# A change to a kernel

A Trainium2 kernel in raw Bass. Each change is traced through the code before it is run; then its result is given, and at the end why.

## The inputs

From the reference program:

~~~python
D_MODEL = 1024
BATCH = 1
SEQ = 256
DEPTH = 2
CHUNK = 64
Q_BLOCK = 128
N_MEM = 256
H_A = 4
DQK_A = 64
DV_A = 2 * DQK_A
H_B = 4
DH_B = 64
LEFT_CHUNKS = 8
REL_MAX = 128
H_C = 4
DH_C = 64
H_IDX = 8
D_IDX = 64
TOPK_MAX = 256
D_MIX = H_A * DV_A + H_B * DH_B + H_C * DH_C
SPLITS = (H_A * 2 * DQK_A, H_A * 2 * DQK_A, H_A * DV_A,
          H_B * DH_B, H_B * DH_B, H_B * DH_B,
          H_C * DH_C, H_C * DH_C, H_C * DH_C,
          H_IDX * D_IDX, D_IDX, H_IDX)
N_IN = sum(SPLITS)
H_X = 4
DH_X = D_MODEL // H_X
D_FF = 2816
N_EXPERTS = 8
TOP_K = 2
D_FF_E = 3584
ALPHA = (2.0 * DEPTH) ** 0.25
BETA = (8.0 * DEPTH) ** -0.25
LN_EPS = 1e-5
RMS_EPS = 1e-6
NEG_INF = -1e30
kernel_name = "hybrid_chunk_causal_diff_band_dsa_moe_encoder"
_drawn_inputs = setup_inputs
def setup_inputs(seed: int = 0) -> dict:
    key = jax.random.key(seed)
    ks = jax.random.split(key, 27)
    def nrm(k, shape, scale):
        return jax.random.normal(k, shape, jnp.float32) * scale
    n_dense = (DEPTH + 1) // 2
    n_moe = DEPTH // 2
    return {
        'x': nrm(ks[0], (BATCH, SEQ, D_MODEL), 1.0),
        'mem': nrm(ks[1], (BATCH, N_MEM, D_MODEL), 1.0),
        'w_in': nrm(ks[2], (DEPTH, D_MODEL, N_IN), D_MODEL ** -0.5),
        'lam_q1': nrm(ks[3], (DEPTH, DQK_A), 0.1),
        'lam_k1': nrm(ks[4], (DEPTH, DQK_A), 0.1),
        'lam_q2': nrm(ks[5], (DEPTH, DQK_A), 0.1),
        'lam_k2': nrm(ks[6], (DEPTH, DQK_A), 0.1),
        'diff_norm_g': 1.0 + nrm(ks[7], (DEPTH, DV_A), 0.02),
        'rel_bias': nrm(ks[8], (DEPTH, H_B, 2 * REL_MAX + 1), 0.1),
        'w_out': nrm(ks[9], (DEPTH, D_MIX, D_MODEL), D_MIX ** -0.5 * BETA),
        'ln1_g': 1.0 + nrm(ks[10], (DEPTH, D_MODEL), 0.02),
        'ln1_b': nrm(ks[11], (DEPTH, D_MODEL), 0.02),
        'xattn_wq': nrm(ks[12], (DEPTH, D_MODEL, D_MODEL), D_MODEL ** -0.5),
        'xattn_wk': nrm(ks[13], (DEPTH, D_MODEL, D_MODEL), D_MODEL ** -0.5),
        'xattn_wv': nrm(ks[14], (DEPTH, D_MODEL, D_MODEL), D_MODEL ** -0.5),
        'xattn_wo': nrm(ks[15], (DEPTH, D_MODEL, D_MODEL), D_MODEL ** -0.5 * BETA),
        'ln2_g': 1.0 + nrm(ks[16], (DEPTH, D_MODEL), 0.02),
        'ln2_b': nrm(ks[17], (DEPTH, D_MODEL), 0.02),
        'ffn_w1': nrm(ks[18], (n_dense, D_MODEL, D_FF), D_MODEL ** -0.5),
        'ffn_w3': nrm(ks[19], (n_dense, D_MODEL, D_FF), D_MODEL ** -0.5),
        'ffn_w2': nrm(ks[20], (n_dense, D_FF, D_MODEL), D_FF ** -0.5 * BETA),
        'moe_router': nrm(ks[21], (n_moe, D_MODEL, N_EXPERTS), D_MODEL ** -0.5),
        'moe_w1': nrm(ks[22], (n_moe, N_EXPERTS, D_MODEL, D_FF_E), D_MODEL ** -0.5),
        'moe_w3': nrm(ks[23], (n_moe, N_EXPERTS, D_MODEL, D_FF_E), D_MODEL ** -0.5),
        'moe_w2': nrm(ks[24], (n_moe, N_EXPERTS, D_FF_E, D_MODEL), D_FF_E ** -0.5 * BETA),
        'ln3_g': 1.0 + nrm(ks[25], (DEPTH, D_MODEL), 0.02),
        'ln3_b': nrm(ks[26], (DEPTH, D_MODEL), 0.02),
    }
def setup_inputs(seed=0):
    import zlib
    import numpy as np
    out = dict(_drawn_inputs(seed))
    spreads = {}
    factors = {'diff_norm_g': 5.533, 'rel_bias': 7.602}
    for name, (base, spread) in spreads.items():
        noise = np.random.default_rng([zlib.crc32(name.encode()), seed]).standard_normal(out[name].shape)
        drawn = base * np.exp(spread * noise) if base else spread * noise
        out[name] = __import__('jax').numpy.asarray(drawn.astype(out[name].dtype))
    for name, factor in factors.items():
        out[name] = (out[name] * factor).astype(out[name].dtype)
    return out
~~~

## The kernel

This version passes the check below. Parts that the changes do not touch are left out, as marked.

~~~python
import math
from contextlib import ExitStack
import numpy as np
import concourse.bass as bass
from concourse import mybir
P = 128
F32 = mybir.dt.float32
F32R = mybir.dt.float32r
BF16 = mybir.dt.bfloat16
I32 = mybir.dt.int32
ALU = mybir.AluOpType
ACT = mybir.ActivationFunctionType
# ... lines 13 to 28 left out
    def __init__(self, sem, per_layer, step=1):
        self.sem, self.per_layer, self.step = sem, per_layer, step
# ... lines 31 to 36 left out
        self.eng, self.sem, self.n = eng, sem, 0
# ... lines 38 to 110 left out
at = PLAN.index(("tile", "KX3", "a"))
PLANS[0] = [x for x in PLANS[0][:at] + PLANS[0][at + 1:at + 5] + PLANS[0][at:at + 1] + PLANS[0][at + 5:]]
INNER = [("ahead", "KX2", "a")]
STEPS_DONE = [(x, layer) for plan, layer in ((PLANS[0], 0), (INNER, 0), (PLANS[1], 1)) for x in plan]
TILES = [(x[1], layer + (x[0] == "ahead")) for x, layer in STEPS_DONE if x[0] in ("tile", "ahead", "sums")]
TILE_NO = {tile: i for i, tile in enumerate(TILES)}
FOUR = {"OA0": 4, "OA1": 5, "TC1": 4, "YA1": 4, "TX2": 4, "HX2": 4, "HT2": 4, "HF2": 4,
        "TC2": 5, "YB1": 5, "TX3": 5, "HX3": 5, "HT3": 5, "HF3": 5}
BANK = {}
for tile in TILES:
    if tile in (("HT2", 0), ("HT3", 0)):
        BANK[tile] = 5 if tile[0] == "HT2" else 0
    elif tile[0] in FOUR and tile not in (("HF2", 1), ("HF3", 1)):
        BANK[tile] = FOUR[tile[0]]
    else:
        BANK[tile] = 6 + sum(b >= 6 for b in BANK.values()) % 2
EARLIER = {tile: [t for t in TILES[:i] if BANK[t] == BANK[tile]][-1:] for i, tile in enumerate(TILES)}
LAST = {x[1]: "v" if x[2] == "s" else x[2] for x in PLAN + PLANS[1] if x[0] == "tile"}
TAKEN_NO = {tile: sum(LAST[t[0]] == LAST[tile[0]] for t in TILES[:i + 1]) for i, tile in enumerate(TILES)}
# ... lines 130 to 136 left out
SLOTS = 3
def through(group):
    return GROUPS.index("C0" if group == "B0" else group) + 1
def hybrid_encoder(nc, x, mem, w_in, lam_q1, lam_k1, lam_q2, lam_k2, diff_norm_g, rel_bias, w_out,
                   ln1_g, ln1_b, xattn_wq, xattn_wk, xattn_wv, xattn_wo, ln2_g, ln2_b,
                   ffn_w1, ffn_w3, ffn_w2, moe_router, moe_w1, moe_w3, moe_w2, ln3_g, ln3_b, out):
    _, SEQ, D = x.shape
    N_MEM = mem.shape[1]
    DEPTH = w_in.shape[0]
    N_IN = w_in.shape[2]
    D_FF = ffn_w1.shape[2]
    N_EXPERTS, D_FF_E = moe_w1.shape[1], moe_w1.shape[3]
    KT = D // P
    TB = SEQ // P
    ALPHA = (2.0 * DEPTH) ** 0.25
    assert (SEQ, N_MEM, D, TB, KT, DEPTH) == (256, 256, 1024, 2, 8, 2)
# ... lines 153 to 170 left out
    PAIRS = D_FF // (2 * P)
    assert PAIRS % 2 == 1 and PAIRS * 2 * P == D_FF
    FFN = len(PIECES[0])
    INSIDE = FFN + 3 * PAIRS - 1
    FFN_LAST = INSIDE + len(PIECES[1])
    BEGINS = [0, INSIDE, FFN_LAST + 1]
    PIECE_NO = {piece: begin + i for begin, part in zip(BEGINS, PIECES) for i, piece in enumerate(part)}
# ... lines 178 to 180 left out
    REFILL = {(ends(name, layer) if (name, layer) != ("KX2", 1) else name, layer): g
              for (name, layer), g in PIECE_NO.items()}
    ALL = BEGINS[2] + len(PIECES[2])
    EXTRA = (2 * SEQ - 1) // (P + 1)
    assert EXTRA == 3 and TB == 2
    with ExitStack() as ctx:
        def sb(name, shape, dt=F32):
            return ctx.enter_context(nc.sbuf_tensor(name, shape, dt))
        def sem(name):
            return ctx.enter_context(nc.semaphore(name))
        PS = ctx.enter_context(nc.psum_tensor("PS", [P, 8, 512], F32))
        floats = {}
        arena_at = 0
        for name, n in (("RAW", SLOTS * PIECE), ("SPH", SLOTS * PIECE), ("SPL", SLOTS * PIECE),
                        ("QK", M_ALL * SEQ), ("VN", TB * D), ("KX", KT * N_MEM), ("VX", TB * D),
                        ("XTH", KT * SEQ), ("XTL", KT * SEQ), ("YMH", KT * N_MEM), ("YML", KT * N_MEM),
                        ("E", 3072), ("PT", 3072), ("H", TB * D),
# ... lines 198 to 203 left out
        def over(name, shape, dt=F32, region=None, at=0):
            return nc.alloc_sbuf_tensor_at(name, shape, dt, offset=arena_base + 4 * (floats[region or name] + at))
        RAW = over("RAW", [P, SLOTS * PIECE])
        SPH = over("SPH", [P, SLOTS * PIECE], F32R)
        SPL = over("SPL", [P, SLOTS * PIECE], F32R)
        QK = over("QK", [P, M_ALL, SEQ])
        H = over("H", [P, TB, D])
        N = sb("N", [P, TB, D])
        VN = over("VN", [P, TB, D])
        KX = over("KX", [P, KT, N_MEM])
        VX = over("VX", [P, TB, D])
        XTH = over("XTH", [P, KT, SEQ], F32R)
        XTL = over("XTL", [P, KT, SEQ], F32R)
        YMH = over("YMH", [P, KT, N_MEM], F32R)
        YML = over("YML", [P, KT, N_MEM], F32R)
        E = over("E", [P, 3072])
        PT = over("PT", [P, 3072])
        WI = sb("WI", [P, TB, H_IDX])
        GB = sb("GB", [P, 2, D])
        gb_at = nc.sbuf_base - 4 * 2 * D
        HK = over("HK", [P, 2, H_B, P])
# ... lines 225 to 248 left out
        wi_turned = PT[:, 0:SEQ]
# ... lines 250 to 257 left out
        EV = {
            "A0": E[:, 0:1024].rearrange("p (h k) -> p h k", k=P),
            "A1": E[:, 1024:3072].rearrange("p (h k) -> p h k", k=2 * P),
            "B0": E[:, 0:512].rearrange("p (h k) -> p h k", k=P),
            "C0": E[:, 512:1024].rearrange("p (h k) -> p h k", k=P),
            "B1": E[:, 1024:2048].rearrange("p (h k) -> p h k", k=2 * P),
            "C1": E[:, 2048:3072].rearrange("p (h k) -> p h k", k=2 * P),
            "X0": E[:, 0:1024].rearrange("p (h k) -> p h k", k=2 * P),
            "X1": E[:, 1024:2048].rearrange("p (h k) -> p h k", k=2 * P),
        }
        DOT = {1: E[:, 1024:3072].rearrange("p (h k) -> p h k", k=2 * P),
               0: E[:, 0:1024].rearrange("p (h k) -> p h k", k=P)}
# ... lines 270 to 293 left out
        def tile_bank(name, layer):
            return PS[:, BANK[name, layer], :]
# ... lines 296 to 304 left out
        S3H = {"a": SPH[:, second_free], "b": over("S3bh", [P, PIECE], F32R, "E")[:]}
        S3L = {"a": SPL[:, second_free], "b": over("S3bl", [P, PIECE], F32R, "PT", 1024)[:]}
        S2H = {"a": over("S2ah", [P, PIECE], F32R, "H")[:], "b": over("S2bh", [P, PIECE], F32R, "E", PIECE)[:]}
# ... lines 308 to 311 left out
        XGH = over("XGH", [P, KT, PAIR * P], F32R, "XTH")
        XGL = over("XGL", [P, KT, PAIR * P], F32R, "XTL")
# ... lines 314 to 317 left out
        LASTH, LASTL = [over(f"LAST{x}", [P, FE], F32R, f"XT{x}")[:] for x in "HL"]
        small_at = turned_at + 2 * FE
        small = over("small", [P, 2 * FE], F32, "RAW", small_at)
        SIL, HID = small[:, 0:FE], small[:, FE:2 * FE]
        ONES = over("ONES", [P, TB, PAIR * P], F32, "RAW", PIECE)
        ONET = over("ONET", [P, PAIR, TB, P], F32R, "RAW", small_at + 2 * FE)
        YH = over("YH", [P, HALF], F32R, "RAW", small_at + 2 * FE + PAIR * TB * P)[:]
        YL = over("YL", [P, HALF], F32R, "RAW", small_at + 2 * FE + PAIR * TB * P + HALF)[:]
# ... lines 326 to 331 stand in the diff
        iota_s = sb("iota_s", [P, 2 * P])
        before = sb("before", [P, P])
        ones = sb("ones", [P, P])
        router = sb("router", [P, KT, N_EXPERTS])
        logit = over("logit", [P, TB, 16], F32, "RAW", tables_at)
        best = over("best", [P, TB, 8], F32, "RAW", tables_at + 32)
# ... lines 338 to 401 left out
        rows_done = Signal(sem("rows_done"), 2)
        acc_ready = Signal(sem("acc_ready"), 16)
        sum_done = Signal(sem("sum_done"), 12)
        var_ready = Signal(sem("var_ready"), 8)
        rstd_ready = Signal(sem("rstd_ready"), 8)
        norm_done = Signal(sem("norm_done"), 6)
# ... lines 408 to 413 stand in the diff
        ffn_lo = sem("ffn_lo")
        ffn_down = sem("ffn_down")
        ffn_first_rows = sem("ffn_first_rows")
        def by_place(name):
            return {c: sem(f"{name}_{c}") for c in "ab"}
        loaded1, loaded3, loaded2 = by_place("loaded1"), by_place("loaded3"), by_place("loaded2")
# ... lines 420 to 474 left out
        def used(eng, g):
# ... lines 476 to 482 left out
            p, part = (g - FFN + 1) // 3, (g - FFN + 1) % 3
            if g == FFN_LAST:
                eng.wait_ge(ffn_down, PAIRS)
            elif g == FFN:
                eng.wait_ge(ffn_g, 1)
            elif g == FFN + 1:
                eng.wait_ge(ffn_u, 1)
            elif part == 0:
                eng.wait_ge(ffn_g, p + 1)
            elif part == 1:
                eng.wait_ge(ffn_down, p)
            else:
                eng.wait_ge(ffn_u, p + 1)
# ... lines 496 to 509 left out
        def _(sp):
            for b in range(TB):
                sp.dma_start(N[:, b, :], x[0, b * P:(b + 1) * P, :]).then_inc(s_x, 16)
            def small_rows():
                for b in range(TB):
                    sp.dma_start(E[:, b * D:(b + 1) * D], mem[0, b * P:(b + 1) * P, :]).then_inc(s_mem, 16)
                sp.wait_ge(rows_blank, 1)
                for i, (gg, bb) in enumerate([(ln3_g, ln3_b), (ln1_g, ln1_b), (ln2_g, ln2_b)]):
                    r = i * 2 * KT
                    first, layers = (KT, 1) if i == 0 else (0, DEPTH)
                    for rows, src in ((rows_g, gg), (rows_b, bb)):
                        sp.dma_start(rows[r + first:r + 2 * KT, :],
# ... lines 522 to 525 left out
            def layer_pieces(part):
# ... lines 527 to 530 left out
                for name, layer in PIECES[part]:
# ... lines 532 to 691 left out
        def _(pe):
            mm = pe.matmul
            def turn(dst, src, n=P):
                return pe.transpose(dst, src, iden[0:n, 0:n])
            def mm3(dst, wh, wl, xh, xl, start, stop):
                mm(dst, wh, xh, start=start, stop=False)
                mm(dst, wh, xl, start=False, stop=False)
                return mm(dst, wl, xh, start=False, stop=stop)
# ... lines 700 to 723 left out
            def taken(name, layer):
                who = LAST[name]
                pe.wait_ge(tile_taken[who], TAKEN_NO[name, layer])
# ... lines 727 to 750 left out
            def fold():
                pe.wait_ge(fold_ready, 1)
                mm(PS[:, 5, 64:64 + 2 * N_EXPERTS], ones[:], folds[:], start=True, stop=True).then_inc(fold_made, 1)
# ... lines 754 to 767 left out
            def project_small(g, layer):
                bank = begin("KI", layer)
                WH, WL = [w[:, 0:KT * P].rearrange("p (t n) -> p t n", t=KT) for w in parts(g)]
# ... lines 771 to 782 left out
            def project_turned(name, g, XH, XL, layer):
                bank = begin(name, layer)
                WH, WL = [by_tiles(w) for w in parts(g)]
# ... lines 786 to 794 left out
            def rows_product(dsts, g, XH, XL):
                WH, WL = [by_tiles(w) for w in parts(g)]
# ... lines 797 to 806 left out
            def accumulate(name, layer):
# ... lines 808 to 810 left out
                WH, WL = [by_half(w) for w in parts(PIECE_NO[name, layer])]
                first = j % 2 * (KT // 2)
# ... lines 813 to 902 left out
            def scores_x(b, layer):
                if b == 0:
                    taken(ends("KX3", layer), layer)
                group_free(f"X{b}", layer)
                for h in range(H_X):
                    if b == 0:
                        taken(f"QX{h}", layer)
                    for c in range(2):
                        last = mm(score(f"X{b}", h), QK[:, 2 * h + c, b * P:(b + 1) * P], KX[:, 2 * h + c, :],
# ... lines 912 to 926 left out
            def values_a(b, layer):
# ... lines 928 to 931 left out
                for name in ["VA0", "VA1"] + halves:
                    taken(name, layer)
                for h in range(H_A):
                    for k, part in enumerate(halves):
                        last = mm(bank[:, h * P:(h + 1) * P], PTV[part][:, h, :], VN[:, k, h * P:(h + 1) * P],
                                  start=(k == 0), stop=(k == len(halves) - 1))
                ready(last)
            def values_bc(b, layer):
                bank = begin(f"OBC{b}", layer)
                for name in ["VC"] + (["TB0", "TC0"] if b == 0 else ["TB1", "TB2", "TC1", "TC2"]):
                    taken(name, layer)
                for g, off in (("B", 512), ("C", 768)):
                    halves = [f"T{g}0"] if b == 0 else [f"T{g}1", f"T{g}2"]
                    for h in range(4):
                        c = off - 512 + h * 64
                        for k, part in enumerate(halves):
                            last = mm(bank[:, c:c + 64], PTV[part][:, h, :],
# ... lines 949 to 951 left out
            def values_x(h, layer):
                if h == 0:
                    for name in ("TX2", "TX3", "VX2", "VX3"):
                        taken(name, layer)
                bank = begin(f"OX{h}", layer)
                for c in range(2):
                    for k in range(2):
                        last = mm(bank[:, c * SEQ:(c + 1) * SEQ], VX[:, k, (2 * h + c) * P:(2 * h + c + 1) * P],
# ... lines 960 to 968 left out
            def tile(name, layer):
# ... lines 970 to 982 left out
                elif kind in ("QI", "QA", "KA", "QB", "KB", "QC", "KC", "QX"):
                    project_turned(name, g, XTH, XTL, layer)
                elif kind == "VX":
                    project_rows(name, g, YMH, YML, layer)
                elif kind[0] == "V":
                    project_rows(name, g, XTH, XTL, layer)
# ... lines 989 to 1001 left out
            def body(layer):
                pe.wait_ge(ffn_hidden, layer * PAIRS)
# ... lines 1004 to 1020 left out
            def feed_forward():
                FIRST_FFN = FFN
                def up(slot, split, bank, signal, first=False):
                    pe.wait_ge(lo_done, split)
                    r = slice(slot * PIECE, (slot + 1) * PIECE)
                    WH, WL = by_tiles(SPH[:, r]), by_tiles(SPL[:, r])
                    for m in range(2):
                        c = slice(m * P, (m + 1) * P)
# ... lines 1029 to 1036 stand in the diff
                    pe.wait_ge(ffn_lo, made_)
                    r = slice(slot * PIECE, (slot + 1) * PIECE)
                    WH, WL = by_rows(SPH[:, r]), by_rows(SPL[:, r])
                    for b in range(TB):
                        for f in range(2):
                            for half in range(2):
                                c = slice(half * HALF, (half + 1) * HALF)
                                q = slice(b * P, (b + 1) * P)
                                last = mm3(PS[:, 2 * half + b, :], FHH[:, f, q], FHL[:, f, q], WH[:, f, c],
                                           WL[:, f, c], first and f == 0, final and f == 1)
                        if final and b == 0:
# ... lines 1048 to 1067 stand in the diff
            def mixture():
                pe.wait_ge(chosen_done, 1)
                mm(PS[:, 5, 0:8], before[:], chosen[:, 0, :], start=True, stop=True)
                mm(PS[:, 5, 8:16], before[:], chosen[:, 1, :], start=True, stop=False)
                mm(PS[:, 5, 8:16], ones[:], chosen[:, 0, :], start=False, stop=True).then_inc(rank_ready, 1)
                mm(PS[:, 1, 0:8], ones[:], chosen[:, 0, :], start=True, stop=False)
                mm(PS[:, 1, 0:8], ones[:], chosen[:, 1, :], start=False, stop=True).then_inc(count_ready, 1)
                pe.wait_ge(rank_done, 1)
                pe.wait_ge(rows_hi, TB)
                def gather(m, part, k, width=PAIR * P):
                    rows = HRH if part == 0 else HRL
                    if part == 0:
                        pe.wait_ge(one_done, m + 1)
                        after(pe, silu_done, k)
                    for q, bank in enumerate(GATHER_BANKS):
                        if part == 1:
                            pe.wait_ge(gather_hi, m * 4 + (q + 1))
                        for t in range(2):
                            c = slice((2 * q + t) * P, (2 * q + t + 1) * P)
                            for b in range(TB):
                                last = mm(PS[:, bank, t * 2 * P:t * 2 * P + width], rows[:, b, c], ONE[:, b, 0:width],
                                          start=(b == 0), stop=(b == 1))
                        last.then_inc(gather_ready, 1)
                def up(c, which, k, x, fresh_lo=None):
                    after(pe, (lo1 if which == 0 else lo3)[c], k + 1)
                    if c == "a":
                        after(pe, silu_done if which == 0 else hidden_done, k)
                    WH, WL = (S1H, S1L) if which == 0 else (S3H, S3L)
                    WH, WL = [w[c].rearrange("p (t n) -> p t n", t=KT // 2) for w in (WH, WL)]
                    dst = PS[:, 2 + 2 * which, :]
                    ts = range(KT // 2) if c == "a" else range(KT // 2, KT)
                    s = slice(x * P, (x + 1) * P)
                    for i, t in enumerate(ts):
                        mm(dst, XGH[:, t, s], WH[:, i, :], start=(t == 0), stop=False)
                        mm(dst, XGH[:, t, s], WL[:, i, :], start=False, stop=False)
                    if fresh_lo is not None:
                        pe.wait_ge(gather_lo, fresh_lo)
                    for i, t in enumerate(ts):
                        last = mm(dst, XGL[:, t, s], WH[:, i, :], start=False, stop=(t == KT - 1))
                    last.then_inc((g_ready if which == 0 else u_ready)[c], 1)
# ... lines 1108 to 1113 left out
                def last_down(k, n):
                    after(pe, turned_done, k + 1)
                    for half in range(2):
                        q = slice(half * HALF, (half + 1) * HALF)
                        for c in "ab":
                            if half == 0:
                                after(pe, lo2[c], k + 1)
                            WH, WL = by_rows(S1H[c]), by_rows(S1L[c])
                            for f in range(2):
                                r = slice((f if c == "a" else 2 + f) * P, (f + 1 if c == "a" else 3 + f) * P)
                                last = mm3(PS[:, half, :], LASTH[:, r], LASTL[:, r], WH[:, f, q], WL[:, f, q],
                                           False, c == "b" and f == 1)
                        last.then_inc(w2_used["ab"[half]], 1)
                def down(c, k, n, first, final, earlier=True):
                    after(pe, lo2[c], k + 1)
                    if c == "a":
                        after(pe, turned_done, k + 1)
                        if first and earlier:
                            pe.wait_ge(y_lo, n * 2)
                    WH, WL = by_rows(S2H[c]), by_rows(S2L[c])
                    for f in range(2):
                        block = f if c == "a" else 2 + f
                        r = slice(block * P, (block + 1) * P)
                        for half in range(2):
                            q = slice(half * HALF, (half + 1) * HALF)
                            last = mm3(PS[:, half, :], HTH[:, r], HTL[:, r], WH[:, f, q], WL[:, f, q],
                                       first and block == 0, final and block == 3)
                    last.then_inc(w2_used[c], 1)
                def scatter(n, m, x, i, last_step=False):
# ... lines 1143 to 1149 left out
                    for k, part in enumerate(y_parts(half, last_step)):
                        last = mm(scatter_bank(i, last_step), ONET[:, x, b, :], part, start=(k == 0), stop=(k == 1))
# ... lines 1152 to 1160 left out
                def expert(n, m, x, earlier, next_gather=None, besides=None, final=False):
# ... lines 1162 to 1166 left out
                    up("a", 0, k0, x, m * 4 + 4 if x == 0 else None)
                    if earlier:
                        turn_hidden(k0 - 1)
                    up("b", 0, k0, x)
                    up("a", 1, k0, x)
                    up("b", 1, k0, x)
# ... lines 1173 to 1176 left out
                    up("a", 0, k, x)
                    turn_hidden(k - 1)
                    up("b", 0, k, x)
# ... lines 1180 to 1182 left out
                    up("a", 1, k, x)
                    up("b", 1, k, x)
# ... lines 1185 to 1288 left out
        def _(act):
            a = nc.scalar
            act.sem_inc(silu_done, 1)
            def high(dst, src):
                return a.activation(dst, src, ACT.Copy)
            def split(g):
                act.wait_ge(raw_loaded[g % SLOTS], 16 * (g // SLOTS + 1))
                if g >= SLOTS:
                    used(act, g - SLOTS)
                if is_small(g):
                    for dst, src in zip(small_places(SPH, g), small_raw(g)):
                        last = high(dst, src)
                else:
                    last = high(cut(SPH, g), cut(RAW, g))
                last.then_inc(hi_done, 1)
            split(0)
# ... lines 1305 to 1318 left out
            def turned(kind, layer):
                def affine(k):
                    name = f"{kind}{k}"
                    act.wait_ge(tile_ready, TILE_NO[name, layer] + 1)
                    for t in range(2):
                        last = a.activation(TURN[k][:, t * SEQ:(t + 1) * SEQ],
                                            tile_bank(name, layer)[:, t * SEQ:(t + 1) * SEQ],
# ... lines 1326 to 1339 left out
            def take(name, layer):
# ... lines 1341 to 1346 left out
                a.activation(dst, src, ACT.Copy).then_inc(tile_taken["a"], 1)
            def take_high(name, layer):
                act.wait_ge(tile_ready, TILE_NO[name, layer] + 1)
                dst, _, src = split_places(name, layer)
                if name[:2] == "YA":
                    last = a.activation(dst, src, ACT.Copy, scale=gain[:, bass.ds(layer, 1)])
                else:
                    last = a.activation(dst, src, ACT.Copy)
                last.then_inc(part_hi.sem, 1)
            def exps(group, layer):
                i = GROUPS.index(group)
# ... lines 1358 to 1371 left out
            def body(layer):
                for step in PLANS[layer]:
                    kind, name = step[0], step[1]
                    piece = (f"{name}{step[2]}", layer) if kind == "acc" else (name, layer + (kind == "ahead"))
                    if piece in PIECE_NO:
                        g = PIECE_NO[piece] + SLOTS - 1
                        if g < ALL:
                            split(g)
                    if kind == "tile":
                        if name[:2] in NORM_ROW:
                            if name == "HT0" and layer == 0:
                                first_rows()
                                split(1)
# ... lines 1385 to 1407 left out
                    elif kind == "sums" and LAST[name] == "a":
                        act.wait_ge(tile_ready, TILE_NO[name, layer] + 1)
                        a.activation(TURN[int(name[2])], tile_bank(name, layer), ACT.Copy).then_inc(tile_taken["a"], 1)
            def feed_forward():
                def split_ring(slot, loads, held, uses):
                    act.wait_ge(raw_loaded[slot], loads)
                    act.wait_ge(held, uses)
# ... lines 1415 to 1443 stand in the diff
                split(BEGINS[2] + 1)
            def mixture():
                def split2(c, k, last_step=False):
                    act.wait_ge(loaded2[c], (k + 1) * 16)
                    if last_step:
# ... lines 1449 to 1464 left out
                def silu(k):
                    after(act, g_ready["b"], k + 1)
                    after(act, hidden_done, k)
                    a.activation(SIL, PS[:, 2, :], ACT.Silu).then_inc(silu_done, 1)
# ... lines 1469 to 1515 left out
                def pair(p, first=False, final=False, besides=None):
                    expert(p * PAIR, p, 0, not first)
# ... lines 1518 to 1521 left out
                for b in range(TB):
                    last = a.activation(N[:, b, :], H[:, b, :], ACT.Copy, scale=ALPHA)
                last.then_inc(total_begun, 1)
                act.wait_ge(total_begun, 1)
                pair(0, first=True)
# ... lines 1527 to 1548 left out
        def _(dve):
# ... lines 1550 to 1558 left out
            def split(g):
                dve.wait_ge(hi_done, g + 1)
                if is_small(g):
                    for dst, src, hi in zip(small_places(SPL, g), small_raw(g), small_places(SPH, g)):
                        last = low(dst, src, hi)
                else:
                    last = low(cut(SPL, g), cut(RAW, g), cut(SPH, g))
                last.then_inc(lo_done, 1)
# ... lines 1567 to 1575 left out
            def first_rows():
                for k in range(KT // 2):
                    part_hi.wait(dve, 0, PARTED.index(f"HT{k}") + 1)
# ... lines 1579 to 1583 left out
            def tables():
# ... lines 1585 to 1603 left out
                v.tensor_scalar(tail[:, P:2 * P], maskI[t8, 0:P], PT[t8, 2 * P + R - 1:2 * P + R], None,
                                ALU.add).then_inc(tail_done, 1)
# ... lines 1606 to 1617 left out
            def turned(kind, layer):
# ... lines 1619 to 1627 left out
                def split_rows(k):
                    name = f"{kind}{k}"
                    part_hi.wait(dve, layer, PARTED.index(name) + 1)
# ... lines 1631 to 1651 left out
            def take_low(name, layer):
                part_hi.wait(dve, layer, PARTED.index(name) + 1)
# ... lines 1654 to 1691 left out
            def maxima(group, layer):
# ... lines 1693 to 1699 left out
                v.tensor_scalar(nmx[:, i, 0:n], mx[:, i, 0:n], -(SCALE_X if group[0] == "X" else SCALE), None,
                                ALU.mult).then_inc(max_done.sem, 1)
# ... lines 1702 to 1718 left out
            def rows_a(b, layer):
# ... lines 1720 to 1724 left out
                v.tensor_tensor(rows, heads(tile_bank(name, layer)), r0, ALU.mult).then_inc(tile_taken["v"], 1)
# ... lines 1726 to 1752 left out
            def variance(o, b):
                o.link(v.bn_aggr(mv[:, b, :], st[:, b].rearrange("p c s -> p (c s)")))
                v.tensor_scalar(var[:, b:b + 1], mv[:, b, 1:2], LN_EPS, None, ALU.add).then_inc(var_ready.sem, 1)
# ... lines 1756 to 1759 left out
            def normalise(z, b, which, layer):
                rstd_ready.wait(dve, layer, 3 + 2 * which + b)
                v.tensor_scalar(N[:, b, :], z[:, b, :], mv[:, b, 0:1], rstd[:, b:b + 1], ALU.subtract, ALU.mult
                                ).then_inc(norm_done.sem, 1)
            def residual_sum(half, b, first, layer):
                z = H[:, b, half * HALF:(half + 1) * HALF]
                v.scalar_tensor_tensor(out=z, in0=z, scalar=ALPHA, in1=PS[:, 2 * half + b, :], op0=ALU.mult,
                                       op1=ALU.add).then_inc(sum_done.sem, 1)
            def residual_rows(o, which, layer):
                norm_done.wait(dve, layer, 2 * which + 2)
                gb_loaded.wait(dve, layer, which + 1)
                for b in range(TB):
                    o.link(v.tensor_tensor(H[:, b, :], N[:, b, :], GB[:, 0, :], ALU.mult))
                o.link(v.tensor_tensor(H[:, 0, :], H[:, 0, :], GB[:, 1, :], ALU.add))
                v.tensor_tensor(H[:, 1, :], H[:, 1, :], GB[:, 1, :], ALU.add).then_inc(resid_done.sem, 1)
# ... lines 1775 to 1785 left out
            def scaled_rows(b):
                o.link(v.scalar_tensor_tensor(out=N[:, b, :], in0=H[:, b, :], scalar=mv[:, b, 0:1], in1=GB[:, 0, :],
                                              op0=ALU.subtract, op1=ALU.mult))
# ... lines 1789 to 1792 left out
            def normalise_probs(b, layer):
# ... lines 1794 to 1796 left out
                v.tensor_tensor(EV[group], EV[group], r, ALU.mult).then_inc(probs_ready.sem, 1)
# ... lines 1798 to 1803 left out
            def body(layer):
                for step in PLANS[layer]:
                    kind, name = step[0], step[1]
                    piece = (f"{name}{step[2]}", layer) if kind == "acc" else (name, layer + (kind == "ahead"))
                    if piece in REFILL:
                        g = REFILL[piece] + SLOTS - 1
                        if g < ALL:
                            split(g)
                    if kind == "tile":
                        if name[:2] in NORM_ROW:
                            if name == "HT0" and layer == 0:
                                first_rows()
                                split(1)
# ... lines 1817 to 1861 left out
                    elif kind == "fold" and name == 0:
                        dve.wait_ge(s_router, 16)
                        for dst, columns in ((shift, LB), (router, LG)):
                            by_expert = columns[:, 5, :].rearrange("p (t u) -> p t u", u=1).to_broadcast([P, KT, N_EXPERTS])
                            o.link(v.tensor_tensor(dst[:], router[:], by_expert, ALU.mult))
                        v.tensor_reduce(folds[:, 0:N_EXPERTS], router[:].rearrange("p t e -> p e t"), AX, ALU.add)
                        v.tensor_reduce(folds[:, N_EXPERTS:], shift[:].rearrange("p t e -> p e t"), AX, ALU.add
                                        ).then_inc(fold_ready, 1)
                    elif kind == "sums":
                        if name == "HF1":
                            dve.wait_ge(fold_made, 1)
                            o.link(v.tensor_scalar(folded[:, 0:N_EXPERTS], PS[:, 5, 64:72], -1.0, None, ALU.mult))
# ... lines 1874 to 1878 left out
                            scaled_rows(1)
                    elif kind == "residual":
                        residual_rows(o, name, layer)
            def feed_forward(layer):
                o = Order(dve, order_ffn)
                def split_ring(slot, made_):
# ... lines 1885 to 1908 stand in the diff
                split(BEGINS[2])
                for b in range(TB):
                    if b == 0:
                        dve.wait_ge(ffn_first_rows, 1)
                    else:
                        dve.wait_ge(ffn_down, PAIRS)
# ... lines 1915 to 1921 left out
                split(BEGINS[2] + 1)
            def mixture(layer):
                o = Order(dve, order_moe)
                def split2(c, k, last_step=False):
                    dve.wait_ge(hi2[c], k + 1)
                    WH, WL = (S1H, S1L) if last_step else (S2H, S2L)
                    low(WL[c], R2[c][:], WH[c]).then_inc(lo2[c], 1)
                EIGHT = slice(0, N_EXPERTS)
                for b in range(TB):
                    dve.wait_ge(router_ready, b + 1)
                    o.link(v.scalar_tensor_tensor(out=gtmp[:, b, :], in0=folded[:, EIGHT], scalar=mv[:, b, 0:1],
                                                  in1=PS[:, 4 + b, EIGHT], op0=ALU.mult, op1=ALU.add))
                    rstd_ready.wait(dve, layer, 5 + b)
                    o.link(v.scalar_tensor_tensor(out=logit[:, b, EIGHT], in0=gtmp[:, b, :], scalar=rstd[:, b:b + 1],
                                                  in1=folded[:, N_EXPERTS:], op0=ALU.mult, op1=ALU.add))
# ... lines 1937 to 1946 left out
                def gates():
                    dve.wait_ge(exp2_done, 1)
                    o.link(v.tensor_scalar(gw[:, :, 2:3], gw[:, :, 1:2], 1.0, None, ALU.add))
                    o.link(v.reciprocal(gw[:, :, 2:3], gw[:, :, 2:3]))
                    o.link(v.tensor_tensor(gw[:, :, 3:4], gw[:, :, 1:2], gw[:, :, 2:3], ALU.mult))
                    for b in range(TB):
                        o.link(v.tensor_tensor(gate[:, b, :], chosen[:, b, :], gtmp[:, b, :], ALU.subtract))
                        o.link(v.tensor_scalar(gtmp[:, b, :], gtmp[:, b, :], gw[:, b, 2:3], None, ALU.mult))
                        o.link(v.scalar_tensor_tensor(out=gate[:, b, :], in0=gate[:, b, :], scalar=gw[:, b, 3:4],
                                                      in1=gtmp[:, b, :], op0=ALU.mult, op1=ALU.add))
                for b in range(TB):
                    v.scalar_tensor_tensor(out=H[:, b, :], in0=N[:, b, :], scalar=rstd[:, b:b + 1], in1=GB[:, 1, :],
                                           op0=ALU.mult, op1=ALU.add).then_inc(rows_ready, 1)
# ... lines 1960 to 1963 left out
                def list_full():
                    o.link(v.tensor_reduce(full[:, 3:4], ctmp[:], AX, ALU.add))
                    o.link(v.tensor_scalar(ctmp[:], ctmp[:], -64.0, 64.0, ALU.mult, ALU.add))
                    o.link(v.tensor_tensor(cand[:], ctmp[:], iota_s[0:1, EIGHT], ALU.add))
                    for j in range(EXTRA):
                        o.link(v.tensor_reduce(full[:, j:j + 1], cand[:], AX, ALU.min))
                        o.link(v.tensor_scalar(ctmp[:], cand[:], full[:, j:j + 1], 64.0, ALU.is_equal, ALU.mult))
                        o.link(v.tensor_tensor(cand[:], cand[:], ctmp[:], ALU.add))
# ... lines 1972 to 1975 left out
                def one_rows(m, experts, base):
                    after(dve, gather_ready, m * 8)
                    after(dve, onet_ready, m)
                    for x, e in enumerate(experts):
                        for b in range(TB):
                            last = v.tensor_scalar(ONE[:, b, x * P:(x + 1) * P], iota_s[:, base:base + P],
                                                   pick(rank, e, b), pick(chosen, e, b), ALU.is_equal, ALU.mult)
# ... lines 1983 to 1988 left out
                def hidden(k):
# ... lines 1990 to 1992 left out
                    v.tensor_tensor(HID, SIL, PS[:, 4, :], ALU.mult).then_inc(hidden_done, 1)
# ... lines 1994 to 1997 left out
                def add_rows(e, n, i, last_step=False):
# ... lines 1999 to 2001 left out
                    v.scalar_tensor_tensor(out=z, in0=scatter_bank(i, last_step), scalar=pick(gate, e, b), in1=z,
                                           op0=ALU.mult, op1=ALU.add).then_inc(scatter_done, 1)
# ... lines 2004 to 2093 left out
                for b in range(TB):
                    rstd_ready.wait(dve, layer, 7 + b)
                    v.scalar_tensor_tensor(out=H[:, b, :], in0=H[:, b, :], scalar=rstd[:, b:b + 1],
                                           in1=GB[:, 1, :], op0=ALU.mult, op1=ALU.add).then_inc(out_ready, 1)
# ... lines 2098 to 2121 left out
~~~

## The check

Each version is built for the chip and then run in the instruction-level simulator with its race detector on. The run must end, and the outputs must be finite and agree with the reference within bounds. A version can fail by a data race, a semaphore race, a deadlock, NaN or inf, wrong values, a read of memory that it has not written, or a refusal by the build. The simulator fills memory that was never written with NaN and refuses most reads of bytes that still belong to an earlier tile. The race detector takes semaphore waits and drains, with what follows from them, as order. Queue order serves between TensorE's matmuls and transposes, except in the row-tile case below; on another engine it does not order a compute instruction's write after an earlier compute instruction's read, whatever the distance. It also counts as data races, when nothing orders them, two engines on one PSUM bank and 32-partition quadrant, reads included; two matmuls from different row tiles of one tiling mode into one bank and quadrant; and two Pool instructions in which different Q7 cores both read or both write the same 16 partitions, the cores being counted from each operand's start partition. A wait on an engine's compute instruction covers its earlier compute instructions. Most reads of SBUF or PSUM bytes last written under another tensor's name are refused, padding included.

## Change 1, to the kernel above

~~~diff
--- before.py
+++ after.py
@@ -326,6 +326,11 @@
         assert small_at + 2560 == SLOTS * PIECE
         tables_at = small_at + 1536
         FSIL = E[:, 0:512]
+        FG = E[:, 2048:2560].rearrange("p (m t) -> p m t", m=2)
+        FU = E[:, 2560:3072].rearrange("p (m t) -> p m t", m=2)
+        XT = over("XT", [P, 2, KT, SEQ], F32R, "XTH")
+        def ffn_parts(bank):
+            return [PS[:, bank:bank + 3:2, part * SEQ:(part + 1) * SEQ] for part in range(2)]
         FHID = E[:, 512:1024]
         FHH = over("FHH", [P, 2, SEQ], F32R, "E", 1024)
         FHL = over("FHL", [P, 2, SEQ], F32R, "E", 1536)
@@ -408,6 +413,9 @@
         resid_done = Signal(sem("resid_done"), 3)
         ffn_g = sem("ffn_g")
         ffn_silu = sem("ffn_silu")
+        ffn_gate = sem("ffn_gate")
+        ffn_up = sem("ffn_up")
+        ffn_half = sem("ffn_half")
         ffn_u = sem("ffn_u")
         ffn_hidden = sem("ffn_hidden")
         ffn_hi = sem("ffn_hi")
@@ -1029,8 +1037,10 @@
                         for t in range(KT):
                             if first and m == 0:
                                 fresh(8, t, 0)
-                            last = mm3(PS[:, bank, m * SEQ:(m + 1) * SEQ], WH[:, t, c], WL[:, t, c],
-                                       XTH[:, t, :], XTL[:, t, :], t == 0, t == KT - 1)
+                            mm(PS[:, bank + 2 * m, :].rearrange("p (k s) -> p k s", k=2), WH[:, t, c],
+                               XT[:, :, t, :], start=(t == 0), stop=False)
+                            last = mm(PS[:, bank + 2 * m, 0:SEQ], WL[:, t, c], XTH[:, t, :], start=False,
+                                      stop=(t == KT - 1))
                     last.then_inc(signal, 1)
                 def down(slot, split, made_, first=False, final=False):
                     pe.wait_ge(lo_done, split)
@@ -1048,20 +1058,25 @@
                             last.then_inc(ffn_first_rows, 1)
                     last.then_inc(ffn_down, 1)
                 taken("HF2", 0)
+                for bank in (6, 7):
+                    taken(*[t for t in TILES[:TILES.index(("KX2", 1))] if BANK[t] == bank][-1])
                 g = FIRST_FFN
                 up(g % SLOTS, g + 1, 4, ffn_g, first=True)
                 up((g + 1) % SLOTS, g + 2, 5, ffn_u)
-                pe.wait_ge(ffn_silu, 1)
+                pe.wait_ge(ffn_gate, 1)
                 up((g + 2) % SLOTS, g + 3, 4, ffn_g)
                 down((g + 3) % SLOTS, g + 4, 1, first=True)
-                pe.wait_ge(ffn_hidden, 1)
+                pe.wait_ge(ffn_up, 1)
                 up((g + 4) % SLOTS, g + 5, 5, ffn_u)
                 with pe.Fori(2, PAIRS) as p:
-                    pe.wait_ge(ffn_silu, p)
+                    pe.wait_ge(ffn_gate, p)
                     up((g + 2) % SLOTS, p * 3 + g, 4, ffn_g)
                     down((g + 3) % SLOTS, p * 3 + (g + 1), p)
-                    pe.wait_ge(ffn_hidden, p)
+                    pe.wait_ge(ffn_up, p)
                     up((g + 4) % SLOTS, p * 3 + (g + 2), 5, ffn_u)
+                pe.wait_ge(ffn_gate, PAIRS)
+                if BANK["KX2", 1] == 7:
+                    pe.wait_ge(ffn_up, PAIRS)
                 tile("KX2", 1)
                 g = FFN_LAST
                 down(g % SLOTS, g + 1, PAIRS, final=True)
@@ -1415,29 +1430,43 @@
                     r = slice(slot * PIECE, (slot + 1) * PIECE)
                     high(SPH[:, r], RAW[:, r]).then_inc(hi_done, 1)
                 def silu(p):
+                    act.wait_ge(ffn_gate, p + 1)
+                    act.wait_ge(ffn_hidden, p)
+                    a.activation(FSIL, FG.rearrange("p m t -> p (m t)"), ACT.Silu).then_inc(ffn_silu, 1)
+                def gate_half(p):
                     act.wait_ge(ffn_g, p + 1)
+                    act.wait_ge(ffn_silu, p)
+                    a.activation(FG, ffn_parts(4)[1], ACT.Copy).then_inc(ffn_half, 1)
+                def up_half(p):
+                    act.wait_ge(ffn_u, p + 1)
                     act.wait_ge(ffn_hidden, p)
-                    a.activation(FSIL, PS[:, 4, :], ACT.Silu).then_inc(ffn_silu, 1)
+                    a.activation(FU, ffn_parts(5)[1], ACT.Copy).then_inc(ffn_half, 1)
                 def split_hidden(p):
                     act.wait_ge(ffn_hidden, p + 1)
                     act.wait_ge(ffn_down, p)
                     high(FHH[:].rearrange("p f t -> p (f t)"), FHID).then_inc(ffn_hi, 1)
                 g = FFN
                 split(g + 2)
+                gate_half(0)
+                split(g + 3)
                 silu(0)
-                split(g + 3)
+                up_half(0)
                 split_hidden(0)
                 split(g + 4)
                 first = [16 * ((g + 2 + i) // SLOTS + 1) for i in range(3)]
                 with act.Fori(1, PAIRS - 1) as p:
+                    gate_half(p)
+                    split_ring((g + 2) % SLOTS, p * 16 + first[0], ffn_g, p + 1)
                     silu(p)
-                    split_ring((g + 2) % SLOTS, p * 16 + first[0], ffn_g, p + 1)
                     split_ring((g + 3) % SLOTS, p * 16 + first[1], ffn_down, p)
+                    up_half(p)
                     split_hidden(p)
                     split_ring((g + 4) % SLOTS, p * 16 + first[2], ffn_u, p + 1)
+                gate_half(PAIRS - 1)
+                split(INSIDE)
                 silu(PAIRS - 1)
-                split(INSIDE)
                 split(FFN_LAST)
+                up_half(PAIRS - 1)
                 split_hidden(PAIRS - 1)
                 split(BEGINS[2])
                 take("KX2", 1)
@@ -1885,24 +1914,34 @@
                     dve.wait_ge(hi_done, made_)
                     r = slice(slot * PIECE, (slot + 1) * PIECE)
                     low(SPL[:, r], RAW[:, r], SPH[:, r]).then_inc(lo_done, 1)
+                def gate_sum(p):
+                    first, second = ffn_parts(4)
+                    dve.wait_ge(ffn_half, p * 2 + 1)
+                    v.tensor_tensor(FG, FG, first, ALU.add).then_inc(ffn_gate, 1)
                 def hidden(p):
+                    first, second = ffn_parts(5)
+                    dve.wait_ge(ffn_half, p * 2 + 2)
+                    v.tensor_tensor(FU, FU, first, ALU.add).then_inc(ffn_up, 1)
+                    dve.wait_ge(ffn_up, p + 1)
                     dve.wait_ge(ffn_silu, p + 1)
-                    dve.wait_ge(ffn_u, p + 1)
                     dve.wait_ge(ffn_lo, p)
-                    v.tensor_tensor(FHID, FSIL, PS[:, 5, :], ALU.mult).then_inc(ffn_hidden, 1)
+                    v.tensor_tensor(FHID, FSIL, FU.rearrange("p m t -> p (m t)"), ALU.mult).then_inc(ffn_hidden, 1)
                     dve.wait_ge(ffn_hi, p + 1)
                     low(FHL[:].rearrange("p f t -> p (f t)"), FHID, FHH[:].rearrange("p f t -> p (f t)")
                         ).then_inc(ffn_lo, 1)
                 g = FFN
+                gate_sum(0)
                 split(g + 2)
                 split(g + 3)
                 hidden(0)
                 split(g + 4)
                 with dve.Fori(1, PAIRS - 1) as p:
+                    gate_sum(p)
                     split_ring((g + 2) % SLOTS, p * 3 + (g + 3))
                     split_ring((g + 3) % SLOTS, p * 3 + (g + 4))
                     hidden(p)
                     split_ring((g + 4) % SLOTS, p * 3 + (g + 5))
+                gate_sum(PAIRS - 1)
                 split(INSIDE)
                 split(FFN_LAST)
                 hidden(PAIRS - 1)
~~~

### Trace

1. The diff, hunk by hunk.
- Hunk 1: new views `FG` = E[2048:2560] and `FU` = E[2560:3072], each [P,2,256]; new tensor `XT` [P,2,KT,SEQ] F32R over region "XTH"; `ffn_parts(bank)` gives columns 0:256 and 256:512 of banks bank, bank+2.
- Hunk 2: semaphores `ffn_gate`, `ffn_up`, `ffn_half`.
- Hunk 3: `up` replaces `mm3` by two matmuls into bank `bank + 2 * m`; gate uses 4 and 6, up uses 5 and 7; the first reads `XT[:, :, t, :]`.
- Hunk 4: PE waits on the last tiles of banks 6 and 7; `ffn_silu` and `ffn_hidden` waits become `ffn_gate` and `ffn_up`; two waits before `tile("KX2", 1)`.
- Hunk 5: ACT gains `gate_half`, `up_half`; `silu` reads `FG`.
- Hunk 6: DVE gains `gate_sum`; `hidden` adds into `FU` and multiplies by it.

2. Shapes and legality. PAIRS = 2816/256 = 11. The wide matmul writes 2×256 = 512 fp32 columns, one bank; the Trainium skill, page "PSUM — Partial Sum Buffer", limits one matmul output to one bank. The moving operand is [128,2,256] with outer step KT·SEQ = 2048 elements, inside the row and inside 16 bits. `PS[:, 4:7:2, ...]` steps 1024 elements inside the 4096-element row of `PS`. Each `tensor_tensor` takes at most one PSUM input. `XT` adds no space; three semaphores are small growth.

3. Accumulation. At t = 0 the wide matmul has `start=True` and writes all 512 columns of bank 4 (m = 0) or 6 (m = 1). Every later matmul adds: columns 0:256 collect WH·XH + WL·XH, columns 256:512 collect WH·XL. The halves are summed by ACT's copy of `ffn_parts(4)[1]` and DVE's add of `first`. That equals the three terms of `mm3`, with `FG` flattened as (m t), the old layout of bank 4. One group per bank, so no flag clears another group's bits.

4. Address of `XT`. The arena lists `("XTH", KT * SEQ), ("XTL", KT * SEQ)` adjacent, so `XT[:, 0]` covers the 2048 floats of XTH and `XT[:, 1]` the 2048 of XTL. The addresses are right.

5. Who writes those bytes under the name `XT`? `over` calls `nc.alloc_sbuf_tensor_at(name, shape, dt, offset=...)` with name "XT": a separate tensor, not a view of `XTH`. `XT` appears twice in the new version: its declaration and the read `XT[:, :, t, :]` in `up`. No hunk touches a writer of the turned activations. The same `up` still reads `XTH[:, t, :]` as the moving operand of the second matmul, and the passing version read `XTH[:, t, :]` and `XTL[:, t, :]` there, so before the feed-forward these bytes are last written under the names `XTH` and `XTL`. The writing lines are left out, but the old code has no `XT`, so they cannot name it. The check refuses most reads of bytes last written under another tensor's name. The first such read is `up(g % SLOTS, g + 1, 4, ffn_g, first=True)`, m = 0, t = 0, after `fresh(8, t, 0)`: it reads `XT[:, 0, 0, :]` (written as `XTH`) and `XT[:, 1, 0, :]` (written as `XTL`). This is the very first matmul of the feed-forward and happens on every schedule.

6. Is anything met earlier? The new waits `taken(*[...][-1])` pick, for banks 6 and 7, the last tile before ("KX2", 1) in `TILES`. `TILES` is built from PLANS[0], then INNER, so those tiles belong to layer 0's plan; `TAKEN_NO` counts them on `tile_taken[who]`, incremented by ACT and DVE before their own feed-forward. `LAST` holds names from "tile" steps; the lines filling it for "sums" names are not fully printed. These waits are met without any feed-forward work, so PE reaches the read of step 5.

7. `ffn_half` has one incrementer, ACT, in order gate_half(0)=1, up_half(0)=2, gate_half(1)=3, up to up_half(10)=22. DVE waits `p * 2 + 1` and `p * 2 + 2`: 1, 2; 11, 12 at p = 5; 21, 22. Each value has one increment that meets it.

8. Banks 4 and 6. PE writes and increments `ffn_g`; gate_half(p) waits `ffn_g >= p + 1`, reads columns 256:512; gate_sum(p) reads columns 0:256 only after `ffn_half >= 2p + 1`, so ACT and DVE never share the bank. The next gate `up` waits `ffn_gate >= p`, which follows both reads. Banks 5 and 7 run alike: up_half waits `ffn_u`, DVE waits `ffn_half`, PE waits `ffn_up >= p`.

9. `FG`: written by gate_half(p) after `ffn_silu >= p`, so silu(p−1) has read it; gate_sum(p−1) preceded that silu through `ffn_gate`. silu(p) waits `ffn_gate >= p + 1`, and `ffn_hidden >= p` guards `FSIL`. `FU`: up_half(p) waits `ffn_hidden >= p`, covering the multiply of trip p−1; the multiply waits `ffn_up >= p + 1` after DVE's own add. `FG` and `FU` are slices of `E` and written before they are read. Earlier users of E[2048:3072] are groups A1, C1 and `DOT[1]`, in attention ahead of the norm that `ffn_g` follows from.

10. Deadlock? Start: ACT split(g+2) waits `used(g−1)`, a piece before FFN; gate_half(0) needs `ffn_g` = 1. DVE gate_sum(0) gives `ffn_gate` = 1, then split(g+2). PE up 2 needs only split g+1, up 3 needs `ffn_gate` 1 and split g+2. ACT split(g+3) needs `ffn_g` 1, silu(0), up_half(0) needs `ffn_u` 1. DVE split(g+3), hidden(0). `down` gets `ffn_lo` 1. Trip p on ACT: gate_half(p), then rings needing `ffn_g` p+1 and `ffn_down` p; PE's down p needs `ffn_lo` p from hidden(p−1), which precedes gate_sum(p) on DVE; PE's up for `ffn_u` p+1 needs `ffn_up` p, also from hidden(p−1). No cycle. End: `ffn_gate >= 11` comes from gate_sum(10), before split(INSIDE) on DVE; `ffn_up >= 11` needs up_half(10), after ACT's split(FFN_LAST). That lies after step 5 in any case.

11. `tile("KX2", 1)` lands in bank 6 or 7; `pe.wait_ge(ffn_gate, PAIRS)` covers bank 6 and the conditional `ffn_up` wait covers bank 7.

12. Weighing. The synchronisation of banks, `FG`, `FU` and the new semaphores closes, and the arithmetic matches. The fault certain on every schedule is step 5: the first feed-forward matmul reads `XT`, whose bytes were last written as `XTH` and `XTL`. The tail wait of step 10 would come later. The forecast is a refused read of memory that holds another tensor's data.

Verdict before the run: it reads memory that it has not written, or goes out of bounds (chance of passing: 10 in 100).

### Result

The version read memory that it had not written, or went out of bounds.

~~~text
RuntimeError: Attempt to read data for sbuf tensor XT_94 (id: 76) accessed memory that's potentially conflicting with
  - XTH_57 (line 205, 
~~~

## Trying a fix

Step 5 found this fault: the message's XT_94 is the tensor of the new `XT` line, and XTH_57, "line 205", is the separate `XTH`; the message is cut there. One tensor must carry all these reads and writes, so `XTH` and `XTL` become its views.

~~~diff
--- before.py
+++ after.py
@@ -213,6 +213,6 @@
         KX = over("KX", [P, KT, N_MEM])
         VX = over("VX", [P, TB, D])
-        XTH = over("XTH", [P, KT, SEQ], F32R)
-        XTL = over("XTL", [P, KT, SEQ], F32R)
+        XT = over("XT", [P, 2, KT, SEQ], F32R, "XTH")
+        XTH, XTL = XT[:, 0, :, :], XT[:, 1, :, :]
         YMH = over("YMH", [P, KT, N_MEM], F32R)
         YML = over("YML", [P, KT, N_MEM], F32R)
@@ -329,5 +329,4 @@
         FG = E[:, 2048:2560].rearrange("p (m t) -> p m t", m=2)
         FU = E[:, 2560:3072].rearrange("p (m t) -> p m t", m=2)
-        XT = over("XT", [P, 2, KT, SEQ], F32R, "XTH")
         def ffn_parts(bank):
             return [PS[:, bank:bank + 3:2, part * SEQ:(part + 1) * SEQ] for part in range(2)]
~~~

Writers that use `XTH` or `XTL` now write the tensor `XT`, at the same addresses, so the wide matmul reads bytes under their own name. The arena keeps its size. The risks are left-out lines that use the two names as tensors and not as views, and a second fault in the banks 4 to 7 or in `E[2048:3072]`, which the first one hid. Steps 7 to 11 close that synchronisation, so a pass is more likely than not. Chance of passing: 77 in 100.

The patched version passed the check.

The pass confirms that the read under one name is accepted, and that no second fault in the bank pairs, `FG`, `FU` or the new waits lay behind it in the simulator; the patched version was not run on a chip. Addresses, operations and waits are the same as in the failing version, so the patch satisfies the check's rule on names and adds no order: the program does the same as before, and only the check is quiet. It gives up nothing of the change.

## Why change 1 failed

The check's rule decides the case: most reads of bytes last written under another tensor's name are refused, and this matmul's read of `XT` is one of them. It is a rule of the check. The kernel before the change kept it by reading `XTH[:, t, :]` and `XTL[:, t, :]`. To this read only the checker objects: the two regions are adjacent in the arena, and the read waits at `fresh(8, t, 0)` as the old one did. No chip run is shown.

The trace in hindsight. The forecast was right, and step 5 decided it. Step 5 rested partly on left-out writer lines; the message bears it out for `XTH`. Steps 6, 9 and 10 rested on left-out lines as well: `LAST` for "sums" tiles, the earlier users of `E`, and the first branches of `used`. The patched version keeps those waits, the views `FG` and `FU` and the bank layout of steps 8 and 11, and it passes, which bears these steps out in the simulator.

To carry over. When a change lays a new tensor over existing ones with `alloc_sbuf_tensor_at` to read them as one operand, check that the last write of the bytes before each read is made under the name that the read uses. Declaring the wide tensor once and slicing the old names from it satisfies the rule.
